# A change to a kernel

A Trainium2 kernel in raw Bass. Each change is traced through the code before it is run; then its result is given, and at the end why.

## The inputs

From the reference program:

~~~python
D_MODEL = 1024
BATCH = 1
SEQ = 512
DEPTH = 1
CHUNK = 64
Q_BLOCK = 128
ROPE_THETA = 500000.0
EPS = 1e-6
NEG = -1e30
MLA_HEADS = 8
MLA_Q_LORA = 384
MLA_KV_LORA = 256
MLA_NOPE = 64
MLA_ROPE = 32
MLA_V = 64
DSA_HEADS = 8
DSA_HEAD_DIM = 64
DSA_ROT = DSA_HEAD_DIM // 4
IDX_HEADS = 8
IDX_DIM = 64
IDX_ROT = IDX_DIM // 4
DSA_TOPK_MAX = 256
N_GROUPS = 8
EXPERTS_PER_GROUP = 4
N_EXPERTS = N_GROUPS * EXPERTS_PER_GROUP
EXPERT_FF = 256
TOPK_IN_GROUP = 2
IN_SIZES = (
    MLA_Q_LORA,
    MLA_KV_LORA,
    MLA_ROPE,
    DSA_HEADS * DSA_HEAD_DIM,
    DSA_HEADS * DSA_HEAD_DIM,
    DSA_HEADS * DSA_HEAD_DIM,
    IDX_HEADS * IDX_DIM,
    IDX_DIM,
    IDX_HEADS,
    D_MODEL,
    D_MODEL,
)
IN_WIDTH = sum(IN_SIZES)
MEM_LEN = 256
HEAD_DIM = 64
SB_HEADS = 8
SB_WIDTH = SB_HEADS * HEAD_DIM
DIL_CONFIG = ((128, 1), (512, 4), (2048, 16))
N_DIL_GROUPS = 3
DIL_HEADS_PER_GROUP = 4
DIL_HEADS = N_DIL_GROUPS * DIL_HEADS_PER_GROUP
DIL_WIDTH = DIL_HEADS * HEAD_DIM
def setup_inputs(seed=0):
    out = dict(first_inputs(seed))
    for name, value in second_inputs(seed + 1).items():
        if name != "x":
            out[name + "_2"] = value
    return out
def setup_inputs(seed=0):
    import zlib
    import numpy as np
    out = dict(_drawn_inputs(seed))
    spreads = {}
    factors = {'mla_q_norm_g': 4.127,
     'mla_kv_norm_g': 3.608,
     'b_router_group': 4.617,
     'b_router_expert': 5.729,
     'g_mix_2': 5.387,
     'g_mem_2': 8.0,
     'g_q_dil_2': 8.0,
     'g_k_dil_2': 8.0,
     'g_q_mem_2': 8.0,
     'g_k_mem_2': 8.0,
     'b_gate_2': 8.0,
     'g_ffn_2': 41.086}
    for name, (base, spread) in spreads.items():
        noise = np.random.default_rng([zlib.crc32(name.encode()), seed]).standard_normal(out[name].shape)
        drawn = base * np.exp(spread * noise) if base else spread * noise
        out[name] = __import__('jax').numpy.asarray(drawn.astype(out[name].dtype))
    for name, factor in factors.items():
        out[name] = (out[name] * factor).astype(out[name].dtype)
    return out
~~~

## The kernel

This version passes the check below. Parts that the changes do not touch are left out, as marked.

~~~python
from contextlib import ExitStack
import numpy as np
import concourse.bass as bass
from concourse import mybir
F32 = mybir.dt.float32
F32R = mybir.dt.float32r
U32 = mybir.dt.uint32
I32 = mybir.dt.int32
ALU = mybir.AluOpType
ACT = mybir.ActivationFunctionType
AX = mybir.AxisListType
EPS = 1e-6
NEG = -1e30
CONST = {}
# ... lines 15 to 21 left out
GAIN = {}
# ... lines 23 to 133 left out
        self.sem, self.value, self.base = sem, base, base
    def __call__(self, count):
        return self.sem, self.base + count
    def up(self, by):
        self.value += by
        return self.sem, by
class Own:
    def __init__(self, sem):
        self.sem, self.n = sem, 0
# ... lines 143 to 148 left out
def span(k, w=128):
    return slice(w * k, w * k + w)
def program(nc, d, out, sizes):
    ctx = ExitStack()
    with ctx:
        def sb(name, shape, c, dt=F32):
            t = c.enter_context(nc.sbuf_tensor(name, shape, dt))
            return t[(slice(None),) * len(shape)]
# ... lines 157 to 163 left out
        def sem(name, new=False):
            if new or not spare:
                s = Signal(ctx.enter_context(nc.semaphore(name)), 0)
            else:
                s = spare.pop(0)
            if not new:
                taken.append(s)
            return s
# ... lines 172 to 176 left out
        bank = [ctx.enter_context(nc.psum_tensor(f"bank{k}", [128, 512], F32))[:, :] for k in range(8)]
        C = sb("C", [128, NCONST], ctx)
        X, XC = sb2("X", [128, 4, 1024], ctx)
        HTh = XC.rearrange("p b (k n) -> p (b k) n", k=2)
        G = sb("G", [128, NGAIN], ctx)
        cc = lambda n: C[:, CONST[n][0]:CONST[n][0] + CONST[n][1]]
        gg = lambda n: G[:, GAIN[n][0]:GAIN[n][0] + GAIN[n][1]]
        ident = cc("ident")
        vs, as_ = Own(sem("dve_step").sem), Own(sem("act_step").sem)
        in_x, in_c, in_g = sems("in_x in_c in_g")
        n_sq, n_var, n_root, n_rows, n_turn, n_keptA, n_keptV = sems("n_sq n_var n_root n_rows n_turn n_keptA n_keptV")
        cw = ctx.enter_context(ExitStack())
        HT, HTl = sb2("HT", [128, 8, 512], cw)
        NS = 3
        w_at = nc.sbuf_base
        W2 = [sb2(f"W{k}", [128, 4096], cw) for k in range(NS)]
# ... lines 193 to 197 left out
        def w_src(n):
            return d["weights"][int(offs[n]):int(offs[n + 1])].rearrange("(p f) -> p f", p=128)
# ... lines 200 to 231 left out
        def warm(e, times, bk, w=512):
            for _ in range(times):
                e.matmul(bank[bk][:, 0:w], ident, C[:, 0:w], start=True, stop=True)
# ... lines 235 to 288 left out
        class Attention:
# ... lines 290 to 375 left out
            def act(self, e, step):
# ... lines 377 to 391 left out
                if 0 <= n < self.n:
# ... lines 393 to 398 left out
                    e.activation(p, p if self.bias else self.banks[0][:, 0:kn], ACT.Exp, bias=self.NM[:, n:n + 1],
                                 scale=-1.0 if self.bias else self.scale, accum_out=self.RS[:, n:n + 1]).then_inc(*self.powered.up(1))
# ... lines 401 to 405 left out
        with ExitStack() as c0:
# ... lines 407 to 442 left out
            with ExitStack() as c1:
# ... lines 444 to 491 left out
                place = lambda u: 16 * (u // 8) + u % 8
# ... lines 493 to 727 left out
            class Gates:
# ... lines 729 to 859 left out
                def dve(self, e):
# ... lines 861 to 865 left out
                    for m in range(8):
# ... lines 867 to 882 left out
                        e.tensor_tensor(r(self.YL[:, m, :]), g[0], self.YH[:, m, :], ALU.subtract).then_inc(*self.y_lo.up(1))
# ... lines 884 to 888 left out
            with ExitStack() as c1:
# ... lines 890 to 893 left out
                with nc.Block() as block:
# ... lines 895 to 898 left out
                    def _(e):
                        load_weights(e, 15)
                        e.wait_ge(*zeros(1))
                        for j in range(11):
                            e.dma_start(d["hs"][span(j), :].rearrange("p (r c) -> p r c", r=4),
                                        ZR.unsqueeze(1).to_broadcast([128, 4, 257])).then_inc(*hs_zero.up(16))
                        load_weights(e, 20)
                        e.wait_ge(*g1.gated(16))
                        e.dma_start(X, d["x"].rearrange("(b p) n -> p b n", p=128)).then_inc(*in_x.up(16))
# ... lines 908 to 913 left out
        NT, NO = 8, 3
        NU = 4 * (NT + NO)
        SEQ = []
# ... lines 917 to 923 left out
        LAST_AT = {t: max(n for n in range(NU) if SEQ[n][0] == t) for t in range(NT + NO)}
# ... lines 925 to 927 left out
        HS, OS = d["hs"], d["os"]
        with ExitStack() as c0:
            second_at = nc.sbuf_base
            XN = sb("XN", [128, 4, 1028], c0)
            UP = [sb2(f"UP{n}", [128, 4096], c0) for n in range(2)] + [tuple(x.rearrange("p k n -> p (k n)") for x in (HT, HTl))]
            DN = [sb2(f"DN{n}", [128, 2048], c0) for n in range(3)]
# ... lines 934 to 939 left out
            def load_up(e, n):
                x = 4 * SEQ[n][0] + SEQ[n][1]
                e.dma_start(UP[n % 3][0], d["wup"][span(x), :]).then_inc(*up_in[n % 3].up(16))
            def load_dn(e, n):
                x = 4 * SEQ[n][0] + SEQ[n][1]
                e.dma_start(DN[n % 3][0], d["wdn"][span(x), :]).then_inc(*dn_in[n % 3].up(16))
            UH = [W2[0][1], W2[1][1]]
            DH = [W2[2][1][:, span(n, 2048)] for n in range(2)]
            (m_hturn, m_hxh, m_hxl, m_uph, m_upl, m_dnh, m_dnl, m_up, m_silu, m_hn, m_turn, m_hhh, m_hhl, m_down, m_out, m_add) = sems(
                "m_hturn m_hxh m_hxl m_uph m_upl m_dnh m_dnl m_up m_silu m_hn m_turn m_hhh m_hhl m_down m_out m_add")
            def act_up(e, n):
                e.wait_ge(*(up_in if NORMAL(n) else up_over)[n % 3](nth(n)))
                if n >= 2:
                    e.wait_ge(*m_up(n - 1))
                for half_ in range(2):
                    c = span(half_, 2048)
                    e.activation(r(UH[n % 2][:, c]), UP[n % 3][0][:, c], ACT.Copy).then_inc(*m_uph.up(1))
            def dve_up(e, n):
                for half_ in range(2):
                    c = span(half_, 2048)
# ... lines 960 to 966 stand in the diff
            with ExitStack() as c1:
                norm = Norm(c1, "ffn", 1, 1, HT, "ffn", rows=XN)
                ME, msq = sb("ME", [128, 2, 1024], c1), sb("msq", [128, 1024], c1)
                sm, rm, vm, tm2 = (sb(n, [128, 2], c1) for n in ("sm2", "rm2", "vm2", "tmm2"))
                FR = sb("FR", [128, 1024], c1)
                fr_in = sem("fr_in")
                LG, GO, EX = sb("LG", [128, 4, 40], c1), sb("GO", [128, 4, 8], c1), sb("EX", [128, 4, 8], c1)
                g8, f8, g2, f2 = (sb(n, [128, 4, 8], c1) for n in ("g8", "f8", "g2", "f2"))
                i8, i2 = (sb(n, [128, 4, 8], c1, U32) for n in ("i8", "i2"))
# ... lines 976 to 988 stand in the diff
                        e.dma_start(FR, d["frow"]).then_inc(*fr_in.up(16))
                        e.dma_start(ME, d["mem"].rearrange("(b p) n -> p b n", p=128)).then_inc(*me_in.up(16))
                        load_weights(e, 21)
                        load_up(e, 0)
                        load_dn(e, 0)
# ... lines 994 to 999 stand in the diff
                        norm.pe_turn(e)
                        norm.wait(e)
                        wait_weight(e, 20)
                        for tb in range(4):
# ... lines 1004 to 1041 stand in the diff
                        e.activation(s1[:, 3, :], s1[:, 2, :], ACT.Exp).then_inc(*e_exp2.up(1))
# ... lines 1043 to 1052 stand in the diff
                            e.wait_ge(vs.sem, vs(i))
                        norm.dve_scale(e)
# ... lines 1055 to 1071 stand in the diff
                        for tb in range(4):
                            k = vs(e.max(g8[:, tb, :], LG[:, tb, 0:8]))
                        e.wait_ge(vs.sem, k)
                        e.tensor_tensor(EX, LG[:, :, 0:8], g8[:, :, 0:1].to_broadcast([128, 4, 8]), ALU.subtract).then_inc(*e_off.up(1))
# ... lines 1076 to 1078 left out
                        then(e.tensor_copy(f8, i8))
                        e.tensor_tensor(GO, cc("iota")[:, 0:8].unsqueeze(1).to_broadcast([128, 4, 8]), f8[:, :, 0:1].to_broadcast([128, 4, 8]),
                                        ALU.is_equal).then_inc(*e_group.up(1))
                        e.wait_ge(*e_exp(1))
                        k = vs(e.tensor_reduce(s1[:, 0, :], EX, AX.X, ALU.add))
                        e.wait_ge(*e_group(1))
                        then(e.tensor_scalar(off, GO, -NEG, NEG, ALU.mult, ALU.add))
                        vs(e.reciprocal(s1[:, 1, :], s1[:, 0, :]))
                        then(e.tensor_tensor(o2.rearrange("p t (g x) -> p t g x", g=8), LG[:, :, 8:40].rearrange("p t (g x) -> p t g x", g=8),
                                             off.unsqueeze(3).to_broadcast([128, 4, 8, 4]), ALU.add))
                        for tb in range(4):
                            k = vs(e.max(g2[:, tb, :], o2[:, tb, :]))
                        e.wait_ge(vs.sem, k)
                        e.tensor_tensor(s1[:, 2, :], g2[:, :, 1], g2[:, :, 0], ALU.subtract).then_inc(*e_off2.up(1))
# ... lines 1093 to 1126 stand in the diff
                        then(e.tensor_reduce(GI, GT, AX.X, ALU.add))
                        then(e.tensor_scalar(GI, GI, 512.0, None, ALU.mult))
                        then(e.tensor_tensor(IF, cc("rows").unsqueeze(1).to_broadcast([128, NO, 4]), col(GI).to_broadcast([128, NO, 4]), ALU.add))
# ... lines 1130 to 1154 stand in the diff
                    e.wait_ge(*hr_in[place(t) - 1](16 * (t // 2 if t < NT else t - NT) + 16))
                if b:
                    e.wait_ge(*m_hxl(b))
                for q in range(4):
                    i = e.transpose(bank[3][:, span(q)], HR(t)[:, span(4 * part + q)], ident)
                i.then_inc(*m_hturn.up(1))
            def act_build(e, t, part):
                b = BUILT[t, part]
                e.wait_ge(*m_hturn(b + 1))
                if before(t) >= 0:
                    e.wait_ge(*m_up(LAST_AT[before(t)] + 1))
                e.activation(r(HXh[place(t) - 1][:, span(part, 4), :]), bank[3].rearrange("p (a b) -> p a b", a=4), ACT.Copy).then_inc(*m_hxh.up(1))
            def dve_build(e, t, part):
# ... lines 1168 to 1170 left out
                e.tensor_tensor(r(HXl[place(t) - 1][:, s, :]), bank[3].rearrange("p (a b) -> p a b", a=4), HXh[place(t) - 1][:, s, :], ALU.subtract).then_inc(*m_hxl.up(1))
            out_at = second_at + 57408
            qT, kT, svs = (nc.alloc_sbuf_tensor_at(f"s{x}T", [128, 4, 512], F32, offset=out_at + 8192 * n)[:, :, :] for n, x in enumerate("qkv"))
            rows2 = UP[0][0].rearrange("p (b n) -> p b n", b=4)
            SQ, VA, RT, TM = (SLU[0][:, span(n, 8)] for n in range(4))
            norm2 = Norm(c0, "mix2", None, 2, None, "mix2", rows=rows2)
# ... lines 1177 to 1183 stand in the diff
            stage = DN[0][0].rearrange("p (b n) -> p b n", b=4)
            FREE[21], FREE[22], FREE[23] = q_mm(4), q_mm(8), q_mm(12)
            JW = [[nc.alloc_sbuf_tensor_at(f"J{n}{s}", [128, 3072], F32, offset=w_at + 24576 * s + 12288 * (n == "h"))[:, :] for n in ("w", "h", "l")] for s in range(2)]
            jw_hi, jw_lo, j_mm = sem("jw_hi", True), sem("jw_lo", True), sem("j_mm", True)
            def load_job(e, t):
                if t >= 26:
                    e.wait_ge(*j_mm(4 * (t - 26) + 4))
                e.dma_start(JW[t % 2][0][:, 0:sizes[t]], w_src(t)).then_inc(*w_in[t % NS].up(16))
# ... lines 1192 to 1198 left out
            def dve_job(e, t, part):
                c = span(part, sizes[t] // 2)
                e.wait_ge(*jw_hi(2 * (t - 24) + part + 1))
                e.tensor_tensor(r(JW[t % 2][2][:, c]), JW[t % 2][0][:, c], JW[t % 2][1][:, c], ALU.subtract).then_inc(*jw_lo.up(1))
# ... lines 1203 to 1211 left out
            def dve_second(e, g):
                raw, hi, lo = SECOND[g]
                for n in range(2):
                    e.wait_ge(*qw_hi(2 * g + n + 1))
                    e.tensor_tensor(r(lo[:, span(n, 2048)]), raw[:, span(n, 2048)], hi[:, span(n, 2048)], ALU.subtract).then_inc(*qw_lo.up(1))
# ... lines 1217 to 1233 stand in the diff
                    e.activation(r(HTh[:, k, :]), bank[k], ACT.Copy, scale=norm2.gain[:, k:k + 1]).then_inc(*h2_hi.up(1))
                act_second(e, 1)
                e.wait_ge(*n_rows(12))
                for tb in range(4):
                    e.activation(XN[:, tb, 0:1024], XN[:, tb, 0:1024], ACT.Copy, scale=RT[:, tb:tb + 1]).then_inc(*f_fin.up(1))
                act_second(e, 2)
            def dve_two_norms(e):
                e.wait_ge(*f_sq(8))
                k = vs(e.tensor_scalar(VA[:, 0:4], SQ[:, 0:4], 1.0 / 1024, EPS, ALU.mult, ALU.add))
# ... lines 1243 to 1248 left out
                for b in range(4):
                    e.tensor_scalar(rows2[:, b, :], XN[:, b, 0:1024], RT[:, 4 + b:5 + b], None, ALU.mult).then_inc(*n_rows.up(1))
                for k in range(8):
                    e.wait_ge(*h2_hi(k + 1))
                    e.scalar_tensor_tensor(r(HTl[:, k, :]), bank[k], norm2.gain[:, k:k + 1], HTh[:, k, :], ALU.mult, ALU.subtract).then_inc(*h2_lo.up(1))
                dve_second(e, 1)
                dve_second(e, 2)
            def pe_first_products(e):
# ... lines 1257 to 1268 left out
                for u in range(8, 16):
# ... lines 1270 to 1273 left out
                    for k in range(8):
                        c = span(k, 512)
                        e.matmul(bank[u - 8], r(HTl[:, k, span(tb)]), r(hi[:, c]), start=k == 0, stop=False)
# ... lines 1277 to 1302 stand in the diff
                return (svs, stage)[u // 4 - 2][:, u % 4, :], 1.0
            def builds(step):
                return [(t, part) for at, t, part in BUILDS if at == step]
            def act_down(e, n):
# ... lines 1307 to 1312 stand in the diff
                e.tensor_tensor(r(DN[n % 3][1]), DN[n % 3][0], DH[n % 2], ALU.subtract).then_inc(*m_dnl.up(1))
            with nc.Block() as block:
                @block.gpsimd
                def _(e):
                    for step in range(-3, NU):
                        n = step + 3
                        if 2 <= n < NU and not NORMAL(n):
                            x = 4 * (SEQ[n][0] - NT) + SEQ[n][1]
                            if n >= 3:
                                e.wait_ge(*m_up(n - 2))
# ... lines 1323 to 1325 left out
                        if 3 <= n < NU and not NORMAL(n):
                            x = 4 * (SEQ[n][0] - NT) + SEQ[n][1]
                            e.wait_ge(*m_down(n - 2))
                            e.indirect_dma_start(DN[n % 3][0], None, d["wdn"][:, :], bass.IndirectOffsetOnAxis(ap=IX[:, x:x + 1], axis=0),
                                                 bounds_check=4095, oob_is_err=False).then_inc(*dn_over[n % 3].up(16))
                    e.wait_ge(*os_done(16 * (NT + NO)))
                    for tb in range(4):
                        off = bass.IndirectOffsetOnAxis(ap=SL_[:, tb:tb + 1], axis=0)
# ... lines 1334 to 1343 stand in the diff
                            e.wait_ge(*m_up(n - 2))
                            load_up(e, n)
                        n = step
                        if n < NU and SEQ[n][1] == 3:
                            t = SEQ[n][0] + (2 if NORMAL(n) else 1)
                            if t < (NT if NORMAL(n) else NT + NO):
                                load_rows(e, t)
                        n = step + 1
                        if 3 <= n < NU and NORMAL(n):
                            e.wait_ge(*m_down(n - 2))
# ... lines 1354 to 1363 stand in the diff
                            t = SEQ[n][0]
                            e.wait_ge(*m_out(2 * ENDED.index(t) + 2))
                            e.dma_start(OS[span(t), :], OT).then_inc(*os_done.up(16))
                    for tb in range(4):
# ... lines 1368 to 1375 stand in the diff
                    e.dma_start(WM, w_src(MQ)).then_inc(*m_in.up(16))
                    e.wait_ge(*q_mm(8))
# ... lines 1378 to 1382 left out
                        e.wait_ge(*(q_keptV if tb % 2 else q_keptA)(7 + tb // 2))
                        e.dma_start(d["mqs"][span(tb), :], stage[:, tb, :]).then_inc(*mq_done.up(16))
# ... lines 1385 to 1391 stand in the diff
                        n = step
                        if n < NU:
                            t = SEQ[n][0]
                            xh, xl, wh, wl = HXh[place(t) - 1], HXl[place(t) - 1], UH[n % 2], UP[n % 3][1]
                            e.wait_ge(*m_hxl(BUILT[t, 1] + 1))
                            if n >= 2:
                                e.wait_ge(*m_hn(n - 1))
# ... lines 1399 to 1405 left out
                            i.then_inc(*m_up.up(1))
                        n = step - 1
                        if 0 <= n < NU:
                            e.wait_ge(*m_hn(n + 1))
                            if n:
                                e.wait_ge(*m_hhl(n))
# ... lines 1412 to 1415 left out
                        if 0 <= n < NU:
                            t, x = SEQ[n]
                            e.wait_ge(*m_hhl(n + 1))
# ... lines 1419 to 1422 left out
                            hh, hl, wh, wl = HHh[n % 3], HHl[n % 3], DH[n % 2], DN[n % 3][1]
                            for half_ in range(2):
                                bk = bank[(4 if t < NT else 6) + half_]
# ... lines 1426 to 1429 left out
                                    i = e.matmul(bk, r(hh[:, span(q)]), r(wh[:, c]), start=False, stop=x == 3 and q == 1, skip_group_check=True)
# ... lines 1431 to 1442 stand in the diff
                        n = step
                        if n < NU:
                            e.wait_ge(*m_up(n + 1))
                            if n >= 2:
                                e.wait_ge(*m_hn(n - 1))
                            e.activation(SLU[n % 2], bank[n % 2][:, 0:256], ACT.Silu).then_inc(*m_silu.up(1))
                        n = step - 1
                        if 0 <= n < NU:
                            e.wait_ge(*m_turn(n + 1))
                            if n >= 3:
                                e.wait_ge(*m_down(n - 2))
# ... lines 1454 to 1459 left out
                        if 0 <= n < NU and SEQ[n][1] == 3:
                            t = SEQ[n][0]
                            e.wait_ge(*m_down(n + 1))
                            if ENDED.index(t):
                                e.wait_ge(*os_done(16 * ENDED.index(t)))
                            for half_ in range(2):
                                e.activation(OT[:, span(half_, 512)], bank[(4 if t < NT else 6) + half_], ACT.Copy).then_inc(*m_out.up(1))
# ... lines 1467 to 1469 left out
                    for u in range(0, 16, 2):
# ... lines 1471 to 1476 left out
                        dst, scale = second_out(u)
                        e.activation(dst, bank[u % 8], ACT.Copy, scale=scale).then_inc(*q_keptA.up(1))
                @block.vector
                def _(e):
# ... lines 1481 to 1483 left out
                    for step in range(NU + 2):
                        n = step
                        if n < NU:
# ... lines 1487 to 1490 left out
                            e.scalar_tensor_tensor(HN[n % 2], SLU[n % 2], HR(t)[:, 1024 + x:1025 + x], bank[n % 2][:, 256:512],
                                                   ALU.mult, ALU.mult).then_inc(*m_hn.up(1))
                        n = step - 1
                        if 0 <= n < NU:
                            e.wait_ge(*m_hhh(n + 1))
                            e.tensor_tensor(r(HHl[n % 3]), bank[2][:, 0:256], HHh[n % 3], ALU.subtract).then_inc(*m_hhl.up(1))
# ... lines 1497 to 1503 left out
                    for tb in range(4):
                        e.wait_ge(*yg_in[tb](16))
                        e.tensor_tensor(X[:, tb, :], X[:, tb, :], XN[:, tb, 0:1024], ALU.add).then_inc(*m_add.up(1))
                        e.wait_ge(*m_add(tb + 1))
                        e.tensor_tensor(XN[:, tb, 0:1024], X[:, tb, :], gg("final"), ALU.mult).then_inc(*f_gain.up(1))
                    dve_two_norms(e)
                    for u in range(1, 16, 2):
# ... lines 1511 to 1516 left out
                        dst, scale = second_out(u)
                        e.tensor_scalar(dst, bank[u % 8], scale, None, ALU.mult).then_inc(*q_keptV.up(1))
        release()
        with ExitStack() as c0:
# ... lines 1521 to 1786 left out
            with ExitStack() as c1:
                oTg = sb("oTg", [128, 3, 2, 512], c1)
                ME = sb("KV", [128, 2, 1024], c1)
                mqT = sb("mqT", [128, 4, 512], c1)
                MT = sb("PM", [128, 8, 256], c1)
# ... lines 1792 to 1967 left out
        with ExitStack() as c0:
# ... lines 1969 to 1973 left out
            RR = 4
            RG = [sb(f"RG{n}", [128, 1024], c0) for n in range(RR)]
# ... lines 1976 to 2089 left out
            with ExitStack() as cx:
# ... lines 2091 to 2203 left out
                def dve_chosen(e, tb, part):
                    def then(i):
                        e.wait_ge(vs.sem, vs(i))
# ... lines 2207 to 2274 left out
                        i = e.tensor_tensor(dst, cc("iota").unsqueeze(1).to_broadcast([128, 4, 128]), IA[:, a, span(n, 4)].unsqueeze(2).to_broadcast([128, 4, 128]), ALU.is_equal)
# ... lines 2276 to 2314 left out
                QF = sum(1 for step in range(NQ) for _ in firsts(step))
                place = lambda q: q % 2 if q < QF else (0, 1, 6, 7)[q % 4]
# ... lines 2317 to 2530 left out
def kernel(**inputs):
# ... lines 2532 to 2537 left out
    d["hs"] = nc.dram_tensor("hs", (1408, 1028), F32, kind="Internal").ap()
    d["os"] = nc.dram_tensor("os", (1408, 1024), F32, kind="Internal").ap()
    d["xs"] = nc.dram_tensor("xs", (512, 1024), F32, kind="Internal").ap()
    d["mkv"] = nc.dram_tensor("mkv", (128, 4, 512), F32, kind="Internal").ap()
# ... lines 2542 to 2547 left out
~~~

## The check

Each version is built for the chip and then run in the instruction-level simulator with its race detector on. The run must end, and the outputs must be finite and agree with the reference within bounds. A version can fail by a data race, a semaphore race, a deadlock, NaN or inf, wrong values, a read of memory that it has not written, or a refusal by the build. The simulator fills memory that was never written with NaN and refuses most reads of bytes that still belong to an earlier tile.

## Change 1, to the kernel above

~~~diff
--- before.py
+++ after.py
@@ -960,7 +960,34 @@
                     e.wait_ge(*m_uph(2 * n + half_ + 1))
                     e.tensor_tensor(r(UP[n % 3][1][:, c]), UP[n % 3][0][:, c], UH[n % 2][:, c], ALU.subtract).then_inc(*m_upl.up(1))
             scattered = sem("scattered", True)
+            MQ, MK, MV = 65, 66, 67
             kv_in = [sem(f"kv_in{n}") for n in range(2)]
+            hr_in = [sem(f"hr_in{n}") for n in range(3)]
+            place = lambda t: 1 + (t % 2 if t < NT else 2)
+            HR = lambda t: XN[:, place(t), :]
+            def before(t):
+                return t - 2 if t < NT else t - 1 if t > NT else -1
+            def load_rows(e, t):
+                if before(t) >= 0:
+                    e.wait_ge(*m_hn(LAST_AT[before(t)] + 1))
+                e.dma_start(HR(t), HS[span(t), :]).then_inc(*hr_in[place(t) - 1].up(16))
+            WKV, KB = UP[2][0], W2[2][0][:, 2048:3072].rearrange("p (b n) -> p b n", b=2)
+            VB = DN[2][0][:, 0:1024].rearrange("p (b n) -> p b n", b=2)
+            KV_BANK = (6, 7, 3, 1)
+            def pe_memory_product(e, p):
+                e.wait_ge(*kv_in[p // 2](16))
+                if p == 3:
+                    e.wait_ge(*m_hn(NU))
+                for k in range(8):
+                    if p == 0 and k % 2 == 0:
+                        e.wait_ge(*k_kept(k // 2 + 1))
+                    i = e.matmul(bank[KV_BANK[p]], MT[:, k, span(p % 2)], WKV[:, span(k, 512)], start=k == 0, stop=k == 7)
+                i.then_inc(*kv_mm.up(1))
+            def act_memory_product(e, p):
+                e.wait_ge(*kv_mm(p + 1))
+                if p == 2:
+                    e.wait_ge(*m_down(NU - 2))
+                e.activation((KB, VB)[p // 2][:, p % 2, :], bank[KV_BANK[p]], ACT.Copy).then_inc(*kv_out.up(1))
             MT = nc.alloc_sbuf_tensor_at("MT", [128, 8, 256], F32, offset=229376 - 8192 - 64)[:, :, :]
             me_in, k_sq, k_var, k_root, k_rows, k_turn, k_kept, kv_mm, kv_out, kv_done = sems(
                 "me_in k_sq k_var k_root k_rows k_turn k_kept kv_mm kv_out kv_done")
@@ -976,13 +1003,15 @@
                 oh, o2, o3 = (sb(n, [128, 4, 32], c1) for n in ("oh", "o2", "o3"))
                 off = sb("off", [128, 4, 8], c1)
                 s1 = sb("s1", [128, 8, 4], c1)
-                RK, SF = sb("RK", [128, 5, 8], c1), sb("SF", [128, 4], c1)
-                TL, EN, T8, T9 = (sb(n, [128, 8], c1) for n in ("TL", "EN", "T8", "T9"))
+                RK, RG, SF = sb("RK", [128, 8, 8], c1), sb("RG", [128, 4, 8], c1), sb("SF", [128, 4], c1)
+                GX, T3, TC = sb("GX", [128, 8], c1), sb("T3", [128, 3], c1), sb("TC", [128, 3, 8], c1)
+                TL, EN, T8 = (sb(n, [128, 8], c1) for n in ("TL", "EN", "T8"))
                 GT, GI, IF = sb("GT", [128, NO, 8], c1), sb("GI", [128, NO], c1), sb("IF", [128, NO, 4], c1)
                 G8, OVER = sb("G8", [128, 8], c1), sb("OVER", [128, 4, 8], c1)
                 e_logit, e_off, e_exp, e_off2, e_exp2, e_count, e_group, e_slot = sems("e_logit e_off e_exp e_off2 e_exp2 e_count e_group e_slot")
                 FREE[20] = e_logit(1)
                 col = lambda a: a.unsqueeze(2)
+                gates_in = []
                 with nc.Block() as block:
                     @block.sync
                     def _(e):
@@ -994,6 +1023,11 @@
                         load_up(e, 1)
                         load_dn(e, 1)
                         load_dn(e, 2)
+                        e.wait_ge(*e_logit(1))
+                        e.dma_start(WKV, w_src(MK)).then_inc(*kv_in[0].up(16))
+                        e.wait_ge(*scattered(64))
+                        for t in (0, 1, NT):
+                            load_rows(e, t)
                     @block.tensor
                     def _(e):
                         warm(e, 8, 7)
@@ -1004,38 +1038,34 @@
                             for k in range(8):
                                 i = e.matmul(bank[0][:, span(tb, 40)], ht(k, tb), weight(20)[:, span(k, 40)], start=k == 0, stop=k == 7)
                         i.then_inc(*e_logit.up(1))
-                        e.wait_ge(*e_group(1))
-                        for tb in range(4):
-                            for b in range(tb + 1):
-                                e.matmul(bank[1][:, span(tb, 8)], cc("before") if b == tb else cc("ones"), GO[:, b, :], start=b == 0, stop=b == tb)
-                        for b in range(4):
-                            i = e.matmul(bank[1][:, 32:40], cc("ones"), GO[:, b, :], start=b == 0, stop=b == 3)
-                        i.then_inc(*e_count.up(1))
                         for k in range(8):
                             for b in range(2):
                                 if k == 0:
                                     e.wait_ge(*k_rows(b + 1))
-                                i = e.transpose(bank[4 + k // 2][:, 256 * (k % 2) + 128 * b:256 * (k % 2) + 128 * b + 128], ME[:, b, span(k)], ident)
+                                i = e.transpose(bank[2 + k // 2][:, 256 * (k % 2) + 128 * b:256 * (k % 2) + 128 * b + 128], ME[:, b, span(k)], ident)
                             if k % 2:
                                 i.then_inc(*k_turn.up(1))
-                        e.wait_ge(*k_kept(4))
-                        e.wait_ge(*e_slot(2))
-                        warm(e, 4, 7)
+                            if k == 3:
+                                e.wait_ge(*e_group(1))
+                                e.matmul(bank[1][:, 0:32], cc("before"), GO.rearrange("p b g -> p (b g)"), start=True, stop=True)
+                                i = e.matmul(bank[1][:, 32:64], cc("ones"), GO.rearrange("p b g -> p (b g)"), start=True, stop=True)
+                                i.then_inc(*e_count.up(1))
+                        pe_memory_product(e, 0)
                     @block.scalar
                     def _(e):
                         norm.act_sums(e)
                         norm.act_root(e)
-                        for k in range(0, 8, 2):
-                            e.wait_ge(*n_turn(8 + k + 1))
-                            e.activation(HT[:, k, :], bank[k], ACT.Copy).then_inc(*n_keptA.up(1))
                         e.wait_ge(*me_in(16))
                         for b in range(2):
                             if b:
                                 e.wait_ge(*k_sq(1))
                             e.activation(msq, ME[:, b, :], ACT.Square, accum_out=sm[:, b:b + 1]).then_inc(*k_sq.up(1))
-                        act_up(e, 0)
                         e.wait_ge(*k_var(1))
                         e.activation(rm, vm, ACT.Sqrt).then_inc(*k_root.up(1))
+                        for k in range(0, 8, 2):
+                            e.wait_ge(*n_turn(8 + k + 1))
+                            e.activation(HT[:, k, :], bank[k], ACT.Copy).then_inc(*n_keptA.up(1))
+                        act_up(e, 0)
                         e.wait_ge(*e_off(1))
                         e.activation(EX, EX, ACT.Exp).then_inc(*e_exp.up(1))
                         e.wait_ge(*e_off2(1))
@@ -1043,10 +1073,11 @@
                         for k in range(8):
                             if k % 2 == 0:
                                 e.wait_ge(*k_turn(k // 2 + 1))
-                            i = e.activation(MT[:, k, :], bank[4 + k // 2][:, span(k % 2, 256)], ACT.Copy, scale=gg("mem2")[:, k:k + 1])
+                            i = e.activation(MT[:, k, :], bank[2 + k // 2][:, span(k % 2, 256)], ACT.Copy, scale=gg("mem2")[:, k:k + 1])
                             if k % 2:
                                 i.then_inc(*k_kept.up(1))
                         act_up(e, 1)
+                        act_memory_product(e, 0)
                     @block.vector
                     def _(e):
                         def then(i):
@@ -1055,17 +1086,19 @@
                         e.wait_ge(*fr_in(16))
                         for b in range(4):
                             e.scalar_tensor_tensor(XN[:, b, 0:1024], X[:, b, :], norm.o[:, b:b + 1], FR, ALU.mult, ALU.mult).then_inc(*n_rows.up(1))
+                        e.wait_ge(*k_sq(2))
+                        e.tensor_scalar(vm, sm, 1.0 / 1024, EPS, ALU.mult, ALU.add).then_inc(*k_var.up(1))
                         vs(e.tensor_scalar(G8, cc("iota")[:, 0:8], 128.0, None, ALU.mult))
+                        vs(e.tensor_scalar(GX, cc("iota")[:, 0:8], 128.0, -128.0 * (NT - 1), ALU.mult, ALU.add))
+                        vs(e.tensor_scalar(T3, cc("iota")[:, 0:3], 128.0, 128.0, ALU.mult, ALU.add))
                         for k in range(1, 8, 2):
                             e.wait_ge(*n_turn(8 + k + 1))
                             e.tensor_copy(HT[:, k, :], bank[k]).then_inc(*n_keptV.up(1))
-                        e.wait_ge(*k_sq(2))
-                        e.tensor_scalar(vm, sm, 1.0 / 1024, EPS, ALU.mult, ALU.add).then_inc(*k_var.up(1))
-                        dve_up(e, 0)
                         e.wait_ge(*k_root(1))
                         dve_newton(e, rm, vm, tm2)
                         for b in range(2):
                             e.tensor_scalar(ME[:, b, :], ME[:, b, :], rm[:, b:b + 1], None, ALU.mult).then_inc(*k_rows.up(1))
+                        dve_up(e, 0)
                         e.wait_ge(*e_logit(1))
                         then(e.tensor_tensor(LG, bank[0][:, 0:160].rearrange("p (t n) -> p t n", t=4),
                                              gg("br").unsqueeze(1).to_broadcast([128, 4, 40]), ALU.add))
@@ -1093,34 +1126,49 @@
                         for tb in range(4):
                             k = vs(e.max_index(i2[:, tb, :], g2[:, tb, :], o2[:, tb, :]))
                         e.wait_ge(vs.sem, k)
-                        then(e.tensor_copy(f2, i2))
+                        e.wait_ge(*e_count(1))
                         io = cc("iota")[:, 0:32].unsqueeze(1).to_broadcast([128, 4, 32])
+                        f = vs(e.tensor_copy(f2, i2))
+                        k = vs(e.tensor_copy(RK, bank[1][:, 0:64].rearrange("p (b g) -> p b g", b=8)))
+                        e.wait_ge(vs.sem, f)
                         vs(e.tensor_tensor(oh, io, f2[:, :, 0:1].to_broadcast([128, 4, 32]), ALU.is_equal))
-                        k = vs(e.tensor_tensor(o3, io, f2[:, :, 1:2].to_broadcast([128, 4, 32]), ALU.is_equal))
+                        f = vs(e.tensor_tensor(o3, io, f2[:, :, 1:2].to_broadcast([128, 4, 32]), ALU.is_equal))
+                        e.wait_ge(vs.sem, k)
+                        k = vs(e.tensor_tensor(RK[:, 5, :], RK[:, 5, :], RK[:, 4, :], ALU.add))
                         e.wait_ge(*e_exp2(1))
-                        then(e.tensor_scalar(s1[:, 4, :], s1[:, 3, :], 1.0, None, ALU.add))
-                        then(e.reciprocal(s1[:, 4, :], s1[:, 4, :]))
-                        then(e.tensor_tensor(s1[:, 5, :], s1[:, 4, :], s1[:, 1, :], ALU.mult))
-                        then(e.tensor_tensor(s1[:, 6, :], s1[:, 5, :], s1[:, 3, :], ALU.mult))
+                        f = vs(e.tensor_scalar(s1[:, 4, :], s1[:, 3, :], 1.0, None, ALU.add))
+                        e.wait_ge(vs.sem, k)
+                        k = vs(e.tensor_tensor(RK[:, 6, :], RK[:, 6, :], RK[:, 5, :], ALU.add))
+                        e.wait_ge(vs.sem, f)
+                        f = vs(e.reciprocal(s1[:, 4, :], s1[:, 4, :]))
+                        e.wait_ge(vs.sem, k)
+                        vs(e.tensor_tensor(RK[:, 1:4, :], RK[:, 1:4, :], RK[:, 4:7, :], ALU.add))
+                        k = vs(e.tensor_tensor(RK[:, 7, :], RK[:, 7, :], RK[:, 6, :], ALU.add))
+                        f = vs(e.tensor_tensor(s1[:, 5, :], s1[:, 4, :], s1[:, 1, :], ALU.mult))
+                        e.wait_ge(vs.sem, k)
+                        k = vs(e.tensor_tensor(TC, RK[:, 7, :].unsqueeze(1).to_broadcast([128, 3, 8]), col(T3).to_broadcast([128, 3, 8]), ALU.is_gt))
+                        e.wait_ge(vs.sem, f)
+                        f = vs(e.tensor_tensor(s1[:, 6, :], s1[:, 5, :], s1[:, 3, :], ALU.mult))
+                        e.wait_ge(vs.sem, k)
+                        k = vs(e.tensor_reduce(TL, TC.rearrange("p j g -> p g j"), AX.X, ALU.add))
                         vs(e.tensor_tensor(oh, oh, col(s1[:, 5, :]).to_broadcast([128, 4, 32]), ALU.mult))
-                        then(e.tensor_tensor(o3, o3, col(s1[:, 6, :]).to_broadcast([128, 4, 32]), ALU.mult))
-                        then(e.tensor_tensor(oh, oh, o3, ALU.add))
-                        vs(e.tensor_reduce(XN[:, :, 1024:1028], oh.rearrange("p t (g x) -> p t x g", g=8), AX.X, ALU.add))
-                        e.wait_ge(*e_count(1))
-                        then(e.tensor_copy(RK, bank[1][:, 0:40].rearrange("p (b g) -> p b g", b=5)))
-                        then(e.tensor_scalar(TL, RK[:, 4, :], 128.0, None, ALU.is_gt))
-                        for j in range(2, 4):
-                            then(e.tensor_scalar(T8, RK[:, 4, :], 128.0 * j, None, ALU.is_gt))
-                            then(e.tensor_tensor(TL, TL, T8, ALU.add))
-                        then(e.tensor_tensor_scan(EN, TL, TL, 0.0, ALU.add, ALU.bypass))
-                        then(e.tensor_tensor(T8, EN, TL, ALU.subtract))
-                        then(e.tensor_scalar(T9, T8, float(NT - 1), 128.0, ALU.add, ALU.mult))
-                        then(e.tensor_tensor(T9, T9, G8, ALU.subtract))
-                        then(e.scalar_tensor_tensor(OVER, RK[:, 0:4, :], 127.5, T9.unsqueeze(1).to_broadcast([128, 4, 8]), ALU.is_gt, ALU.mult))
-                        then(e.tensor_tensor(OVER, OVER, G8.unsqueeze(1).to_broadcast([128, 4, 8]), ALU.add))
-                        then(e.tensor_tensor(RK[:, 0:4, :], RK[:, 0:4, :], OVER, ALU.add))
-                        then(e.tensor_tensor(RK[:, 0:4, :], RK[:, 0:4, :], GO, ALU.mult))
-                        then(e.tensor_reduce(SF, RK[:, 0:4, :], AX.X, ALU.add))
+                        e.wait_ge(vs.sem, k)
+                        k = vs(e.tensor_tensor_scan(EN, TL, TL, 0.0, ALU.add, ALU.bypass))
+                        f = vs(e.tensor_tensor(o3, o3, col(s1[:, 6, :]).to_broadcast([128, 4, 32]), ALU.mult))
+                        e.wait_ge(vs.sem, k)
+                        k = vs(e.tensor_tensor(T8, EN, TL, ALU.subtract))
+                        vs(e.tensor_tensor(RG, RK[:, 0:4, :], G8.unsqueeze(1).to_broadcast([128, 4, 8]), ALU.add))
+                        e.wait_ge(vs.sem, k)
+                        k = vs(e.scalar_tensor_tensor(T8, T8, 128.0, GX, ALU.mult, ALU.subtract))
+                        f = vs(e.tensor_tensor(oh, oh, o3, ALU.add))
+                        e.wait_ge(vs.sem, k)
+                        k = vs(e.scalar_tensor_tensor(OVER, RK[:, 0:4, :], 127.5, T8.unsqueeze(1).to_broadcast([128, 4, 8]), ALU.is_gt, ALU.mult))
+                        e.wait_ge(vs.sem, f)
+                        gates_in.append(vs(e.tensor_reduce(XN[:, :, 1024:1028], oh.rearrange("p t (g x) -> p t x g", g=8), AX.X, ALU.add)))
+                        e.wait_ge(vs.sem, k)
+                        then(e.tensor_tensor(RG, RG, OVER, ALU.add))
+                        then(e.tensor_tensor(RG, RG, GO, ALU.mult))
+                        then(e.tensor_reduce(SF, RG, AX.X, ALU.add))
                         e.tensor_copy(SL_, SF).then_inc(*e_slot.up(1))
                         then(e.tensor_tensor(GT, EN.unsqueeze(1).to_broadcast([128, NO, 8]),
                                              col(cc("iota")[:, 0:NO]).to_broadcast([128, NO, 8]), ALU.is_le))
@@ -1130,25 +1178,17 @@
                         e.tensor_copy(IX, IF.rearrange("p a b -> p (a b)")).then_inc(*e_slot.up(1))
                     @block.gpsimd
                     def _(e):
-                        e.wait_ge(vs.sem, vs.n)
+                        e.wait_ge(vs.sem, gates_in[0])
                         e.wait_ge(*e_slot(1))
                         for tb in range(4):
                             e.indirect_dma_start(HS[:, :], bass.IndirectOffsetOnAxis(ap=SL_[:, tb:tb + 1], axis=0), XN[:, tb, :], None).then_inc(*scattered.up(16))
             OT = XN[:, 0, 0:1024]
-            place = lambda t: 1 + (t % 2 if t < NT else 2)
-            HR = lambda t: XN[:, place(t), :]
             HXh, HXl = ([sb(f"{x}{n}", [128, 8, 128], c0) for n in range(3)] for x in ("HXh", "HXl"))
             SLU, HN = ([sb(f"{x}{n}", [128, 256], c0) for n in range(2)] for x in ("SLU", "HN"))
             HHh, HHl = ([sb(f"{x}{n}", [128, 256], c0) for n in range(3)] for x in ("HHh", "HHl"))
-            hr_in, os_done = [sem(f"hr_in{n}") for n in range(3)], sem("os_done")
+            os_done = sem("os_done")
             yg_in = sems("yg_in0 yg_in1 yg_in2 yg_in3", True)
             FREE[18], FREE[19], FREE[20] = m_up(NU - 1), m_up(NU), m_down(NU)
-            def before(t):
-                return t - 2 if t < NT else t - 1 if t > NT else -1
-            def load_rows(e, t):
-                if before(t) >= 0:
-                    e.wait_ge(*m_hn(LAST_AT[before(t)] + 1))
-                e.dma_start(HR(t), HS[span(t), :]).then_inc(*hr_in[place(t) - 1].up(16))
             def pe_build(e, t, part):
                 b = BUILT[t, part]
                 if part == 0:
@@ -1177,7 +1217,6 @@
             f_gain, f_sq, f_var, f_root, f_fin, q_mm, q_keptA, q_keptV = sems("f_gain f_sq f_var f_root f_fin q_mm q_keptA q_keptV")
             h2_hi, h2_lo, qw_hi, qw_lo = sems("h2_hi h2_lo qw_hi qw_lo")
             m_in, xs_done, mq_done = sem("m_in"), sem("xs_done"), sem("mq_done")
-            MQ, MK, MV = 65, 66, 67
             WM, WMr = (nc.alloc_sbuf_tensor_at(n, [128, 4096], F32, offset=second_at)[:, :] for n in ("WM", "WMr"))
             WVH = nc.alloc_sbuf_tensor_at("WVH", [128, 4096], F32, offset=out_at + 24576)[:, :]
             SECOND = [(W2[0][0], UP[1][1], W2[0][1]), (W2[1][0], UP[0][1], W2[1][1]), (W2[2][0], WVH, W2[2][1]), (WM, UP[1][1], WMr)]
@@ -1217,17 +1256,14 @@
             def act_two_norms(e):
                 e.activation(SLU[1][:, 0:1], cc("ones")[:, 0:1], ACT.Sqrt)
                 act_second(e, 0)
-                act_memory_product(e, 0)
+                act_memory_product(e, 2)
                 for tb in range(4):
-                    if tb == 3:
-                        act_memory_product(e, 1)
                     e.wait_ge(*m_add(tb + 1))
                     e.activation(DN[tb // 2][0][:, span(tb % 2, 1024)], X[:, tb, :], ACT.Square, accum_out=SQ[:, tb:tb + 1]).then_inc(*f_sq.up(1))
                     e.wait_ge(*f_gain(tb + 1))
                     e.activation(rows2[:, tb, :], XN[:, tb, 0:1024], ACT.Square, accum_out=SQ[:, 4 + tb:5 + tb]).then_inc(*f_sq.up(1))
                 e.wait_ge(*f_var(1))
                 e.activation(RT, VA, ACT.Sqrt).then_inc(*f_root.up(1))
-                act_memory_product(e, 2)
                 act_memory_product(e, 3)
                 for k in range(8):
                     e.wait_ge(*n_turn(16 + k + 1))
@@ -1277,26 +1313,6 @@
                         e.matmul(bank[u - 8], r(HTh[:, k, span(tb)]), r(lo[:, c]), start=False, stop=False)
                         i = e.matmul(bank[u - 8], r(HTh[:, k, span(tb)]), r(hi[:, c]), start=False, stop=k == 7)
                     i.then_inc(*q_mm.up(1))
-            WK, WV = UP[2][0], nc.alloc_sbuf_tensor_at("WV", [128, 4096], F32, offset=out_at + 24576)[:, :]
-            KV = DN[2][0].rearrange("p (b n) -> p b n", b=4)
-            KV_BANK = (3, 0, 1, 2)
-            def pe_memory_product(e, p):
-                e.wait_ge(*kv_in[p // 2](16))
-                if p == 1:
-                    e.wait_ge(*m_hn(NU - 1))
-                if p == 2:
-                    e.wait_ge(*m_hn(NU))
-                if p == 3:
-                    e.wait_ge(*m_hhl(NU))
-                w = (WK, WV)[p // 2]
-                for k in range(8):
-                    i = e.matmul(bank[KV_BANK[p]], MT[:, k, span(p % 2)], w[:, span(k, 512)], start=k == 0, stop=k == 7)
-                i.then_inc(*kv_mm.up(1))
-            def act_memory_product(e, p):
-                e.wait_ge(*kv_mm(p + 1))
-                if p == 0:
-                    e.wait_ge(*m_down(NU - 2))
-                e.activation(KV[:, p, :], bank[KV_BANK[p]], ACT.Copy).then_inc(*kv_out.up(1))
             def second_out(u):
                 if u < 8:
                     return (qT, kT)[u // 4][:, u % 4, :], (0.125, 1.0)[u // 4]
@@ -1307,6 +1323,8 @@
                 e.wait_ge(*(dn_in if NORMAL(n) else dn_over)[n % 3](nth(n)))
                 if n >= 2:
                     e.wait_ge(*m_down(n - 1))
+                if n == 1:
+                    e.wait_ge(*kv_done(16))
                 e.activation(r(DH[n % 2]), DN[n % 3][0], ACT.Copy).then_inc(*m_dnh.up(1))
             def dve_down(e, n):
                 e.wait_ge(*m_dnh(n + 1))
@@ -1334,10 +1352,10 @@
                         e.indirect_dma_start(XN[:, tb, 0:1024], None, OS[:, :], off).then_inc(*yg_in[tb].up(16))
                 @block.sync
                 def _(e):
-                    e.wait_ge(*scattered(64))
-                    for t in (0, 1, NT):
-                        load_rows(e, t)
+                    e.wait_ge(*kv_mm(2))
                     load_up(e, 2)
+                    e.wait_ge(*kv_out(2))
+                    e.dma_start(d["mkv"][:, 0:2, :], KB).then_inc(*kv_done.up(16))
                     for step in range(NU + 2):
                         n = step + 3
                         if n < NU and NORMAL(n):
@@ -1354,10 +1372,8 @@
                             load_dn(e, n)
                         if step == NU - 1:
                             e.wait_ge(*m_up(NU - 2))
-                            e.dma_start(WK, w_src(MK)).then_inc(*kv_in[0].up(16))
+                            e.dma_start(WKV, w_src(MV)).then_inc(*kv_in[1].up(16))
                         if step == NU + 1:
-                            e.wait_ge(*m_up(NU))
-                            e.dma_start(WV, w_src(MV)).then_inc(*kv_in[1].up(16))
                             load_weights(e, 23)
                         n = step - 2
                         if 0 <= n < NU and SEQ[n][1] == 3:
@@ -1368,8 +1384,8 @@
                         e.wait_ge(*yg_in[tb](16))
                     load_weights(e, 24)
                     e.wait_ge(*kv_out(4))
-                    e.dma_start(d["mkv"], KV).then_inc(*kv_done.up(16))
-                    e.wait_ge(*kv_done(16))
+                    e.dma_start(d["mkv"][:, 2:4, :], VB).then_inc(*kv_done.up(16))
+                    e.wait_ge(*kv_done(32))
                     e.wait_ge(*f_fin(4))
                     e.dma_start(d["xs"].rearrange("(b p) n -> p b n", p=128), XN[:, :, 0:1024]).then_inc(*xs_done.up(16))
                     e.wait_ge(*xs_done(16))
@@ -1385,7 +1401,7 @@
                     e.wait_ge(*mq_done(64))
                 @block.tensor
                 def _(e):
-                    warm(e, 2, 7)
+                    pe_memory_product(e, 1)
                     for t, part in builds(-2) + builds(-1):
                         pe_build(e, t, part)
                     for step in range(NU + 2):
@@ -1431,12 +1447,15 @@
                             i.then_inc(*m_down.up(1))
                         for t, part in builds(step):
                             pe_build(e, t, part)
-                    for p in range(4):
+                    for p in (2, 3):
                         pe_memory_product(e, p)
+                    e.wait_ge(*m_add(3))
+                    warm(e, 6, 7)
                     e.wait_ge(*kv_out(4))
                     pe_first_products(e)
                 @block.scalar
                 def _(e):
+                    act_memory_product(e, 1)
                     for t, part in builds(-2) + builds(-1):
                         act_build(e, t, part)
                     for step in range(NU + 2):
~~~

### Trace

1. The hunks, in order.
- Hunk 1: `MQ, MK, MV`, `hr_in`, `place`, `HR`, `before`, `load_rows` move up. New: `WKV = UP[2][0]`, `KB` in `W2[2][0][:, 2048:3072]`, `VB` in `DN[2][0]`, `KV_BANK = (6, 7, 3, 1)`, and new memory-product functions.
- Hunk 2: `RK` grows to 8 rows; new `RG`, `GX`, `T3`, `TC`, `gates_in`.
- Hunk 3: the router block's sync queue loads `WKV` after `e_logit(1)`, then three `load_rows` after `scattered(64)`.
- Hunk 4: `ME` transposes move from banks 4-7 to banks 2-5; counts become two matmuls into `bank[1][:, 0:64]`; product 0 runs here; ScalarE moves `msq` and Sqrt ahead of the `HT` copies.
- Hunk 5: `MT` copies read banks 2-5; `act_memory_product(e, 0)` added.
- Hunk 6: VectorE adds `GX`, `T3`, and moves `vm` and `dve_up`.
- Hunk 7: gate and slot arithmetic interleaved, `then` replaced by `k`/`f` waits.
- Hunk 8: GpSimd waits for `gates_in[0]`.
- Later hunks: old definitions removed; products 1-3 redistributed; `mkv` stored in two halves; `kv_done(16)` in `act_down`; `warm(e, 6, 7)` after `m_add(3)`.

2. How a same-engine read must be closed. The Trainium skill, "VectorE: DVE Perf Modes", warns that the drain after an op does not make a read-after-write on that engine safe. It measured that a semaphore or one intervening op removes the stale read on the chip. The check here asks for accesses that something orders, so each read in hunk 7 is tested against a `vs` wait. `vs.sem` is one counter, so a wait on a value covers every lower value.

3. Hunk 7 numbered by `vs` value, with b the count before it.
- b+1 `f2` copy; b+2 `RK` copy; wait b+1.
- b+3 `oh`; b+4 `o3`; wait b+2 closes `RK`.
- b+5 `RK[:, 5, :]`; b+6 `s1[:, 4, :]` plus one, after `e_exp2(1)`; wait b+5.
- b+7 `RK[:, 6, :]`; wait b+6; b+8 `f = vs(e.reciprocal(s1[:, 4, :], s1[:, 4, :]))`.
- `e.wait_ge(vs.sem, k)` with k = b+7.
- b+9 `RK[:, 1:4, :]`, reading rows 4 to 6; b+10 `RK[:, 7, :]`. Both need only b+7, which is met.
- b+11 `f = vs(e.tensor_tensor(s1[:, 5, :], s1[:, 4, :], s1[:, 1, :], ALU.mult))`.

4. Is the read of `s1[:, 4, :]` at b+11 ordered after the reciprocal's write at b+8? The highest value waited for before b+11 is b+7. No `e.wait_ge(vs.sem, f)` stands between the reciprocal and this multiply, and `f` is overwritten by the multiply itself. The next wait, on k = b+10, comes after the multiply is issued. The old code had `then(e.reciprocal(...))`, which waited. Two ops lie between the pair, but neither waits on b+8, and no other engine's semaphore carries the reciprocal's completion. The write and the read of `s1[:, 4, :]` have no semaphore between them, on every schedule.

5. The rest of hunk 7.
- b+12 `TC` follows the wait on b+10. b+13 `s1[:, 6, :]` follows the wait on b+11.
- b+14 `TL` follows b+12. b+15 `oh` reads b+11 and b+3, both covered.
- b+16 scan follows b+14. b+17 `o3` reads b+13, below the waited b+14.
- b+18 `T8` follows b+16. b+19 `RG` reads b+9 and `G8`, covered.
- The wait on b+18 covers b+15 and b+17 for `oh + o3` (b+21).
- `OVER` (b+22) follows b+20; the gate reduce (b+23) follows b+21; `RG + OVER` follows b+22.
Only the reciprocal pair lacks its wait.

6. Slot values. The `ones` matmul puts block totals c0..c3 in rows 4 to 7. Running sums give c0, c0+c1, c0+c1+c2 and the total; rows 1 to 3 gain the earlier blocks' sum, as the old accumulation did. `T3` = 128, 256, 384 matches the old thresholds. `GX` = 128g − 896, so `T8*128 - GX` = 128·(T8 + 7) − 128g, the old `T9`. The second `start=True` in bank 1 clears bits only, and nothing accumulates there. The values agree.

7. PSUM banks in the router block. The transposes into banks 2-5 follow `norm.wait(e)`, whose body is left out. The logits matmul before them reads all eight `ht(k, tb)`, and the passing code already overwrote banks 4-7 and bank 1 from this position. Bank 1 is written at k = 3 after `e_group(1)` and read after `e_count(1)`. Product 0 writes bank 6, which no transpose now uses, and ScalarE reads it after `kv_mm(1)`.

8. Can the router block deadlock? TensorE waits `k_rows` after `e_logit`; VectorE raises `k_rows` before waiting on `e_logit(1)`. VectorE's `k_sq(2)` wait follows its `n_rows` increments, and ScalarE's squares need only `me_in(16)`. `k_var` comes before VectorE's `n_turn` waits. TensorE stops at k = 3 for `e_group(1)`, which VectorE raises before `e_exp(1)`. ScalarE gives `e_exp2` before waiting on `k_turn`. `k_kept(1..4)` need `k_turn(1..4)`, all raised before product 0. The printed waits form no cycle.

9. `WKV` aliases `HT`. The load waits `e_logit(1)`, raised by the last matmul reading `HT`; matmuls complete in program order per "TensorE: Matmul & The Clock Gate". `load_up(e, 2)` overwrites it only after `kv_mm(2)`. The MV load at step NU−1 waits `m_up(41)`, and n = 41 is the last user of `UP[2]`; `m_up(42)` marks n = 41. The passing code loaded `WK` into the same buffer behind the same `m_up(NU - 2)` = `m_up(42)`, so that count is the right one.

10. `KB` and `VB`. `KB` lies in `W2[2]`, whose second view holds `DH[1]` at columns 2048 on. Weight 20 there is last read before `e_logit`, which precedes `kv_mm(1)`. `act_down` with n = 1 waits `kv_done(16)`; the second increment follows `kv_out(4)`, far later. `VB` is written after `m_down(NU - 2)`, and n = 41 is the last user of `DN[2]`.

11. Banks in the expert block. Product 1 writes bank 7 and ScalarE copies it first. The wait that keeps the overflow tiles' down matmuls out of bank 7 is `m_hhl(n + 1)`, raised behind ScalarE's `m_hhh(n + 1)`, which follows that copy. Product 3 writes bank 1 after `m_hn(44)`; n = 43 uses bank 1. The removed `m_hn(NU - 1)` and `m_hhl(NU)` guarded banks 0 and 2, no longer used. `warm(e, 6, 7)` follows `m_add(3)`, which chains back through `yg_in` to `os_done(176)`, after the last `OT` copy.

12. GpSimd and rows. `gates_in[0]` is filled when the vector body is traced, which is written before the gpsimd body. The scatter waits b+23 and `e_slot(1)`. `load_rows` overwrites `XN[:, 1:4, :]` after `scattered(64)`, when all four scatters have read it.

13. Weighing. The unordered pair on `s1[:, 4, :]` from step 4 is in printed lines, occurs on every schedule, and is met in the router block, before the expert block. The other new accesses close on quoted waits or rest on left-out lines. The intervening ops might hide the stale read on silicon, but the race detector is expected to report the missing order. The forecast is a data race between the reciprocal and the multiply into `s1[:, 5, :]`.

Verdict before the run: it fails with a data race (chance of passing: 12 in 100).

### Result

The version failed with a data race.

~~~text
RaceCondition: Single-core race (core 0)
READ(s1) without proper synchronization with prior op WRITE(s1) which is DVE instruction #620, but this READ is only synchronized with DVE instructions through #619.
Prior Instruction I-4943 : DVE Reciprocal wait:S[dve_step]>=272 out=[dt.float32@s1_set+16:[[32, 128], [1, 4]]] in=[dt.float32@s1_set+16:[[32, 128], [1, 4]]]  update:S[dve_step]++1
Current Instruction I-4947 : DVE TensorTensor out=[dt.float32@s1_set+20:[[32, 128], [1, 4]]] in=[dt.float32@s1_set+16:[[32, 128], [1, 4]], dt.float32@s1_set+4:[[32, 128], [1, 4]]] op=AluOpType.mult  update:S[dve_step]++1
~~~

## Trying a fix

Step 4 found this fault. I-4943 is its reciprocal, writing s1_set+16, which is `s1[:, 4, :]`; I-4947 is the multiply into `s1[:, 5, :]`. DVE #620 is b+8, while order reaches only #619, b+7. A wait on the reciprocal's `f` is needed before the multiply; step 5's other pairs are covered.

~~~diff
--- before.py
+++ after.py
@@ -1145,4 +1145,5 @@
                         vs(e.tensor_tensor(RK[:, 1:4, :], RK[:, 1:4, :], RK[:, 4:7, :], ALU.add))
                         k = vs(e.tensor_tensor(RK[:, 7, :], RK[:, 7, :], RK[:, 6, :], ALU.add))
+                        e.wait_ge(vs.sem, f)
                         f = vs(e.tensor_tensor(s1[:, 5, :], s1[:, 4, :], s1[:, 1, :], ALU.mult))
                         e.wait_ge(vs.sem, k)
~~~

The added wait uses the reciprocal's `f` before the multiply replaces that name, so its read of `s1[:, 4, :]` is ordered after the write. The reciprocal was issued earlier on the same queue, so the wait can be met, and no count changes. The remaining risk is a second fault that the race hid, in the moved memory products, their banks or buffers, some of whose guards are left out. That risk looks modest. Chance of passing: 85 in 100.

The patched version passed the check.

The run confirms that the added wait gives the multiply the order it lacked, and no second fault showed; the patched version was not run on a chip. It cures the race under the check's rule: `f` still names the reciprocal there. The patch adds one wait and leaves the order of the interleaved instructions as it was. The moved memory products and bank changes passed with it, but no run tested them alone.

## Why change 1 failed

The deciding rule comes from the message: a VectorE read has to be synchronized with the earlier VectorE write, and program order does not count. Before the change, `then(e.reciprocal(...))` supplied that wait.

The Trainium skill's "VectorE: DVE Perf Modes" measured that one intervening DVE op removes the stale read, and two `RK` adds intervene here, so likely only the checker objects. The VectorE cases measured there are a `[P, 1]` statistic used as the next op's scalar operand and the tail of a tile that the previous op wrote, so carrying the result over to this pair is an inference.

The trace in hindsight. Step 4 decided it, and its count holds.

False steps:
- Step 7, "from this position": the passing code's transposes stood behind `e.wait_ge(*e_group(1))`; the new ones follow the logits with only the `k_rows` waits between, up to k = 3.
- Step 7, "which no transpose now uses": this holds for the `ME` transposes only; bank 6 is still used earlier in this block, where ScalarE copies `bank[6]` into `HT[:, 6, :]` after its `n_turn` wait.
- Step 8, "need only `me_in(16)`": the second square also waits `k_sq(1)`.
- Step 9, "waits `m_up(41)`": `NU - 2` is 42, as the step later says.

Steps 7 and 10 rested on left-out lines: `norm.wait` and weight 20's slot. The patched version keeps those accesses unchanged and passed, so the simulator accepts them. The trace named no second fault, and the run showed none.

To carry over. When `then(...)` chains on VectorE are replaced by interleaved `k`/`f` counters, number every `vs` increment and check that each read follows a wait at or above its writer's count, and each overwrite a wait at or above the counts of the earlier reads and writes of those bytes, or else a wait on another semaphore that carries their completion, or an explicit drain. Look first at any counter that is reassigned before it has been waited on.
